# A change to a kernel

A Trainium2 kernel in Tile for eight cores. Each change is traced through the code before it is run; then its result is given, and at the end why.

## The reference

~~~python
import math
import jax, jax.numpy as jnp
from jax import lax
import numpy as np
D_MODEL = 1024
BATCH = 1
SEQ = 512
DEPTH = 1
CHUNK = 64
Q_BLOCK = 128
FOX_HEADS = 8
FOX_HEAD_DIM = 64
FOX_WIDTH = FOX_HEADS * FOX_HEAD_DIM
DIFF_HEADS = 4
DIFF_HALF_DIM = 64
DIFF_HEAD_DIM = 2 * DIFF_HALF_DIM
DIFF_WIDTH = DIFF_HEADS * DIFF_HEAD_DIM
MIX_WIDTH = FOX_WIDTH + DIFF_WIDTH
IN_COLS = 3 * FOX_WIDTH + FOX_HEADS + 3 * DIFF_WIDTH
PEER_HEADS = 8
PEER_N_KEYS = 128
PEER_N_EXPERTS = PEER_N_KEYS * PEER_N_KEYS
PEER_HALF_DIM = 128
PEER_QUERY_DIM = 2 * PEER_HALF_DIM
PEER_TOPK = 16
PEER_TOKEN_BLOCK = 128
RMS_EPS = 1e-6
kernel_name = "hybrid_fox_diffattn_peer_block"
def _rmsnorm(x, g):
    xf = x.astype(jnp.float32)
    y = xf * lax.rsqrt(jnp.mean(xf * xf, axis=-1, keepdims=True) + RMS_EPS)
    return (y * g.astype(jnp.float32)).astype(x.dtype)
def _alibi_slopes(n):
    return jnp.asarray([2.0 ** (-8.0 * (i + 1) / n) for i in range(n)], dtype=jnp.float32)
def _sweep(body, n_blocks):
    out = lax.map(body, jnp.arange(n_blocks))
    nb, b, h, qb, dv = out.shape
    return out.transpose(1, 0, 3, 2, 4).reshape(b, nb * qb, h * dv)
def _forgetting_attention(q, k, v, log_f):
    seq = q.shape[2]
    scale = FOX_HEAD_DIM ** -0.5
    c = jnp.cumsum(log_f, axis=-1)
    key_pos = jnp.arange(seq)
    def body(i):
        start = i * Q_BLOCK
        qb = lax.dynamic_slice_in_dim(q, start, Q_BLOCK, axis=2)
        cq = lax.dynamic_slice_in_dim(c, start, Q_BLOCK, axis=2)
        t = start + jnp.arange(Q_BLOCK)
        logits = (jnp.einsum('bhqd,bhkd->bhqk', qb, k).astype(jnp.float32) * scale
                  + (cq[..., :, None] - c[..., None, :]))
        mask = key_pos[None, :] <= t[:, None]
        p = jax.nn.softmax(jnp.where(mask, logits, -jnp.inf), axis=-1)
        return jnp.einsum('bhqk,bhkd->bhqd', p.astype(v.dtype), v)
    return _sweep(body, seq // Q_BLOCK)
def _differential_attention(q1, k1, q2, k2, v, lam, lambda_init, subln_g):
    seq = q1.shape[2]
    scale = DIFF_HALF_DIM ** -0.5
    slopes = _alibi_slopes(DIFF_HEADS)
    key_pos = jnp.arange(seq)
    def body(i):
        start = i * Q_BLOCK
        q1b = lax.dynamic_slice_in_dim(q1, start, Q_BLOCK, axis=2)
        q2b = lax.dynamic_slice_in_dim(q2, start, Q_BLOCK, axis=2)
        t = start + jnp.arange(Q_BLOCK)
        dist = jnp.abs(t[:, None] - key_pos[None, :]).astype(jnp.float32)
        alibi = -slopes[:, None, None] * dist[None]
        mask = (key_pos[None, :] // CHUNK) <= (t[:, None] // CHUNK)
        l1 = jnp.einsum('bhqd,bhkd->bhqk', q1b, k1).astype(jnp.float32) * scale + alibi
        l2 = jnp.einsum('bhqd,bhkd->bhqk', q2b, k2).astype(jnp.float32) * scale + alibi
        a1 = jax.nn.softmax(jnp.where(mask, l1, -jnp.inf), axis=-1)
        a2 = jax.nn.softmax(jnp.where(mask, l2, -jnp.inf), axis=-1)
        attn = a1 - lam * a2
        o = jnp.einsum('bhqk,bhkd->bhqd', attn.astype(v.dtype), v)
        return _rmsnorm(o, subln_g) * (1.0 - lambda_init)
    return _sweep(body, seq // Q_BLOCK)
def _peer(xn, w_q, sub_keys, u_tab, v_tab):
    b, s, d = xn.shape
    blocks = xn.reshape(-1, PEER_TOKEN_BLOCK, d)
    def body(xb):
        q = (xb @ w_q).reshape(PEER_TOKEN_BLOCK, PEER_HEADS, 2, PEER_HALF_DIM)
        sc = jnp.einsum('thpd,hpkd->thpk', q, sub_keys).astype(jnp.float32)
        s1, i1 = lax.top_k(sc[:, :, 0], PEER_TOPK)
        s2, i2 = lax.top_k(sc[:, :, 1], PEER_TOPK)
        cand = (s1[..., :, None] + s2[..., None, :]).reshape(PEER_TOKEN_BLOCK, PEER_HEADS, -1)
        cidx = (i1[..., :, None] * PEER_N_KEYS + i2[..., None, :]).reshape(PEER_TOKEN_BLOCK, PEER_HEADS, -1)
        top_s, pos = lax.top_k(cand, PEER_TOPK)
        eidx = jnp.take_along_axis(cidx, pos, axis=-1)
        g = jax.nn.softmax(top_s, axis=-1).astype(xb.dtype)
        u_sel = jnp.take(u_tab, eidx, axis=0)
        hid = jax.nn.gelu(jnp.einsum('thkd,td->thk', u_sel, xb), approximate=False) * g
        v_sel = jnp.take(v_tab, eidx, axis=0)
        return jnp.einsum('thk,thkd->td', hid, v_sel)
    return lax.map(body, blocks).reshape(b, s, d)
def setup_float32(seed: int = 0) -> dict:
    key = jax.random.key(0)
    ks = jax.random.split(key, 17)
    f32 = jnp.float32
    n = lambda k, shape, sc: jax.random.normal(k, shape, f32) * sc
    return {
        "x": n(ks[0], (BATCH, SEQ, D_MODEL), 1.0),
        "norm1_g": 1.0 + n(ks[1], (DEPTH, D_MODEL), 0.02),
        "w_in": n(ks[2], (DEPTH, D_MODEL, IN_COLS), D_MODEL ** -0.5),
        "b_f": 2.5 + n(ks[3], (DEPTH, FOX_HEADS), 0.5),
        "lambda_q1": n(ks[4], (DEPTH, DIFF_HALF_DIM), 0.1),
        "lambda_k1": n(ks[5], (DEPTH, DIFF_HALF_DIM), 0.1),
        "lambda_q2": n(ks[6], (DEPTH, DIFF_HALF_DIM), 0.1),
        "lambda_k2": n(ks[7], (DEPTH, DIFF_HALF_DIM), 0.1),
        "subln_g": 1.0 + n(ks[8], (DEPTH, DIFF_HEAD_DIM), 0.02),
        "w_out": n(ks[9], (DEPTH, MIX_WIDTH, D_MODEL), MIX_WIDTH ** -0.5),
        "norm2_g": 1.0 + n(ks[10], (DEPTH, D_MODEL), 0.02),
        "peer_w_q": n(ks[11], (DEPTH, D_MODEL, PEER_HEADS * PEER_QUERY_DIM), D_MODEL ** -0.5),
        "peer_sub_keys": n(ks[12], (DEPTH, PEER_HEADS, 2, PEER_N_KEYS, PEER_HALF_DIM), PEER_HALF_DIM ** -0.5),
        "peer_u": n(ks[13], (DEPTH, PEER_N_EXPERTS, D_MODEL), D_MODEL ** -0.5),
        "peer_v": n(ks[14], (DEPTH, PEER_N_EXPERTS, D_MODEL), 0.5),
        "final_g": 1.0 + n(ks[15], (D_MODEL,), 0.02),
    }
def reference_float32(x, norm1_g, w_in, b_f, lambda_q1, lambda_k1, lambda_q2, lambda_k2,
              subln_g, w_out, norm2_g, peer_w_q, peer_sub_keys, peer_u, peer_v, final_g):
    b, s, _ = x.shape
    split_pts = np.cumsum([FOX_WIDTH, FOX_WIDTH, FOX_WIDTH, FOX_HEADS, DIFF_WIDTH, DIFF_WIDTH])
    h = x
    for layer in range(DEPTH):
        xn = _rmsnorm(h, norm1_g[layer])
        proj = xn @ w_in[layer]
        qa, ka, va, fa, qb, kb, vb = jnp.split(proj, split_pts, axis=-1)
        heads_a = lambda t: t.reshape(b, s, FOX_HEADS, FOX_HEAD_DIM).transpose(0, 2, 1, 3)
        log_f = jax.nn.log_sigmoid((fa + b_f[layer]).astype(jnp.float32)).transpose(0, 2, 1)
        out_a = _forgetting_attention(heads_a(qa), heads_a(ka), heads_a(va), log_f)
        heads_b = lambda t: t.reshape(b, s, DIFF_HEADS, DIFF_HEAD_DIM).transpose(0, 2, 1, 3)
        qb_h, kb_h, vb_h = heads_b(qb), heads_b(kb), heads_b(vb)
        lambda_init = 0.8 - 0.6 * math.exp(-0.3 * layer)
        lam = (jnp.exp(jnp.sum(lambda_q1[layer].astype(jnp.float32) * lambda_k1[layer].astype(jnp.float32)))
               - jnp.exp(jnp.sum(lambda_q2[layer].astype(jnp.float32) * lambda_k2[layer].astype(jnp.float32)))
               + lambda_init)
        out_b = _differential_attention(
            qb_h[..., :DIFF_HALF_DIM], kb_h[..., :DIFF_HALF_DIM],
            qb_h[..., DIFF_HALF_DIM:], kb_h[..., DIFF_HALF_DIM:],
            vb_h, lam, lambda_init, subln_g[layer])
        mixed = jnp.concatenate([out_a, out_b], axis=-1)
        h = h + mixed @ w_out[layer]
        hn = _rmsnorm(h, norm2_g[layer])
        h = h + _peer(hn, peer_w_q[layer], peer_sub_keys[layer], peer_u[layer], peer_v[layer])
    return _rmsnorm(h, final_g)
_drawn_inputs = setup_float32
def setup_float32(seed=0):
    import zlib
    import numpy as np
    out = dict(_drawn_inputs(seed))
    spreads = {}
    factors = {}
    for name, (base, spread) in spreads.items():
        noise = np.random.default_rng([zlib.crc32(name.encode()), seed]).standard_normal(out[name].shape)
        drawn = base * np.exp(spread * noise) if base else spread * noise
        out[name] = __import__('jax').numpy.asarray(drawn.astype(out[name].dtype))
    for name, factor in factors.items():
        out[name] = (out[name] * factor).astype(out[name].dtype)
    return out
def setup_inputs():
    return {k: jnp.asarray(v).astype(jnp.bfloat16) for k, v in setup_float32(0).items()}
def reference(**inputs):
    out = reference_float32(**{k: v.astype(jnp.float32) for k, v in inputs.items()})
    return jax.tree.map(lambda v: v.astype(jnp.bfloat16), out)
~~~

## The kernel

This version passes the check below. Parts that the changes do not touch are left out, as marked.

~~~python
from concourse import mybir
import concourse.bass as bass
import ml_dtypes
from contextlib import ExitStack
import numpy as np
ALU = mybir.AluOpType
AF = mybir.ActivationFunctionType
# ... lines 8 to 13 stand in the diff
ALL = [list(range(8))]
RECTS = ((0, 1, 16), (1, 2, 8), (2, 4, 5), (4, 8, 3), (8, 16, 1))
NCAND = sum((b - a) * n for a, b, n in RECTS)
def input_shard_spec():
    s = ("core_a", "core_b", "hbm")
    return {
# ... lines 20 to 27 left out
def _consts():
    bf = ml_dtypes.bfloat16
    t = np.arange(128)
    tri = np.where(t[None, :] >= t[:, None], -8.0, 0.0).astype(np.float32)
# ... lines 32 to 38 left out
    exp8 = (s[None, :] == np.arange(8)[:, None]).astype(bf)
    dbias = np.zeros((8, 128, 768), np.float32)
    for r in range(8):
        head, par = r // 2, r % 2
        slope = 2.0 ** (-2 * (head + 1))
        for tile, off, n in ((par, 0, 256), (3 - par, 256, 512)):
# ... lines 45 to 47 left out
            dbias[r, :, off:off + n] = np.where(k // 64 <= q // 64, b, NEG)
# ... lines 49 to 52 left out
    cb[0:8, 256:384] = exp8
    return dict(cb=cb, tri=tri, m2=m2, sel=sel.astype(bf), dbias=dbias)
def kernel(tc, ins, outs):
    with tc.manual_schedule():
        _kernel(tc, ins, outs)
def _kernel(tc, ins, outs):
    nc = tc.nc
    V, S, T, P = nc.vector, nc.scalar, nc.tensor, nc.gpsimd
    dram = {k: nc.inline_tensor(v, name="c_" + k) for k, v in _consts().items()}
    X = mybir.AxisListType.X
    stack = ExitStack()
    block = {}
    def open_exchanges(dsts):
        stack.close()
        block["cc"] = stack.enter_context(tc.collective(replica_groups=ALL, shared_outs=dsts, sems=len(dsts)))
        block["n"] = 0
# ... lines 69 to 75 left out
    AG = "R p f -> S p R f"
    with tc.sbuf_pool(name="sb", bufs=1) as sb, tc.psum_pool(name="ps", bufs=1) as ps:
        cnt = [0]
        def bank(tag="a", bufs=4, shape=(128, 512), dt=F32):
            cnt[0] += 1
            return ps.tile(list(shape), dt, name=f"ps{cnt[0]}", tag=tag, bufs=bufs)
        def f2(name, shape=(128, 512), dt=F32):
            cnt[0] += 1
            return sb.tile(list(shape), dt, name=f"{name}_{cnt[0]}", tag="f2", bufs=8)
        def big(name, shape=(128, 8, 512)):
            return sb.tile(list(shape), BF, name=name, tag="t8", bufs=4)
        def small(name, n, dt=F32, bufs=4):
            cnt[0] += 1
            return sb.tile([128, n], dt, name=f"{name}_{cnt[0]}", tag=name, bufs=bufs)
# ... lines 90 to 97 stand in the diff
        for i, k in enumerate(("lambda_q1", "lambda_k1", "lambda_q2", "lambda_k2")):
            nc.sync.dma_start(lamr[:, i, :], ins[k][0:1, :].to_broadcast([128, 64]))
        rows = sb.tile([8, 128], BF, name="rows")
        P.dma_start(rows[:], ins["norm1_g"][0].rearrange("(k p) -> k p", p=128))
        pid = nc.sync.partition_id()
        warm = sb.tile([128, 512], BF, name="warm")
        V.memset(warm[:], 0.0)
        ones = sb.tile([128, 128], BF, name="ones")
        V.memset(ones[:], 1.0)
        def keep_warm(n):
            junk = bank("g", 2)
            for _ in range(n):
                T.matmul(junk[:], lhsT=ones[:], rhs=warm[:], start=True, stop=True)
        keep_warm(5)
        ident, neg, exp8 = cb[:, 0:128], cb[:, 128:256], cb[0:8, 256:384]
        rows2 = sb.tile([2, 128], BF, name="rows2")
        P.dma_start(rows2[0:1, :], ins["norm2_g"][0:1, :])
        P.dma_start(rows2[1:2, :], ins["subln_g"][0:1, :])
        fg8 = sb.tile([8, 128], BF, name="fg8")
        P.dma_start(fg8[:], ins["final_g"].rearrange("(k p) -> k p", p=128))
        W = sb.tile([128, 8, 577], BF, name="W", tag="w9", bufs=2)
        w = ins["w_in"][0]
        tri = sb.tile([128, 128], F32, name="tri")
        dmask = sb.tile([128, 768], F32, name="dmask", tag="eq", bufs=1)
# ... lines 122 to 132 stand in the diff
        skT = sb.tile([128, 256], BF, name="skT")
        nc.sync.dma_start(skT[:], ins["peer_sub_keys"][0, 0].rearrange("a k c -> (a k) c"), transpose=True)
        UT = [sb.tile([128, 8, 512], BF, name=f"UT{r}", tag="uv", bufs=5) for r in range(4)]
        def load_u(r):
            nc.sync.dma_start(UT[r][:], ins["peer_u"][0][r * 512:(r + 1) * 512, :], transpose=True)
        load_u(0)
# ... lines 139 to 141 left out
        def load_wq():
            V.memset(wod[:, :, 0:1], 0.0)
            V.memset(wq[:, :, 0:1], 0.0)
            nc.sync.dma_start(wod[:], ins["w_out"][0][512:1024, :].rearrange("(h p) c -> p h c", p=128))
            nc.sync.dma_start(wq[:], ins["peer_w_q"][0].rearrange("(k p) c -> p k c", p=128))
        sel = sb.tile([128, 8, 128], BF, name="sel")
        m2 = sb.tile([128, 128], F32, name="m2")
        Vt = [sb.tile([128, 4, 1024], BF, name=f"Vt{r}", tag="uv", bufs=5) for r in range(4)]
        def load_v(r):
            for j in range(4):
                i = r * 4 + j
                nc.sync.dma_start(Vt[r][:, j, :], ins["peer_v"][0][i * 128:(i + 1) * 128, :])
# ... lines 154 to 156 left out
        onef = sb.tile([128, 128], F32, name="onef")
        V.memset(onef[:], 1.0)
        vv = sb.tile([128, 4, 256], BF, name="vv")
        V.memset(vv[:, :, 0:64], 1.0)
        epst = sb.tile([128, 1], F32, name="epst")
        V.memset(epst[:], EPS)
        pv = V.partition_id()
        def rstd_of(out, src, scale):
            S.activation(out, src, AF.Ln, bias=epst[0:out.shape[0], :], scale=scale)
# ... lines 166 to 172 stand in the diff
        rbp = bank("s", 2)
        rb = f2("rb")
        xg = big("xg")
        def gain(k):
            V.tensor_scalar(xg[:, k, :], xT[:, k, :], gcol[:, k:k + 1], None, ALU.mult)
        def square(k, eng):
            if eng is S:
                S.activation(sq[:, k, :], xT[:, k, :], AF.Square)
            else:
                eng.tensor_tensor(sq[:, k, :], xT[:, k, :], xT[:, k, :], ALU.mult)
# ... lines 183 to 186 left out
        for k in range(8):
            if k < 4:
                square(k, S)
            elif k < 6:
                square(k, V)
        iotj = sb.tile([128, 128, 16], BF, name="iotj")
        P.iota(iotj[:], [[1, 128], [0, 16]], base=0, channel_multiplier=0, allow_small_or_imprecise_dtypes=True)
# ... lines 194 to 224 stand in the diff
        zf = sb.tile([128, 4], F32, name="zf")
        V.tensor_copy(rc[:], rcp[:, 0:4])
        V.tensor_tensor(zf[:], pf[:, 0:4], rc[:], ALU.mult)
        V.tensor_scalar(zf[:], zf[:], bfc[:, 0:1], None, ALU.add)
        az = sb.tile([128, 4], F32, name="az")
        V.scalar_tensor_tensor(az[:], zf[:], -1.0, zf[:], ALU.mult, ALU.max)
# ... lines 231 to 251 stand in the diff
        V.tensor_tensor(kd[:], pdk[:], rb[:], ALU.mult)
        qd = sb.tile([128, 2, 128], BF, name="qd")
        sl0 = (pv % 2) * 128
# ... lines 255 to 330 stand in the diff
            ops[h] = op, oz
        def fox_norm(h):
# ... lines 333 to 359 stand in the diff
        hnT = big("hnT")
        rs2 = sb.tile([128, 4], F32, name="rs2")
        rc2 = sb.tile([128, 4], F32, name="rc2")
        qhi = sb.tile([128, 2, 2, 256], BF, name="qhi")
        qlo = sb.tile([128, 2, 2, 256], BF, name="qlo")
        def project(h):
            hl = slice(h * 256, (h + 1) * 256)
            hp = [bank(), bank()]
            for r in range(8):
                for t in range(2):
                    T.matmul(hp[t][:, 0:128], lhsT=wof[t * 64:(t + 1) * 64, r, :], rhs=exg[h][t * 64:(t + 1) * 64, r, 0:128],
                             start=(r == 0), stop=False)
            for t in range(2):
                for r in range(8):
                    if (r % 2 if h == 0 else 1 - r % 2) == t:
                        T.matmul(hp[t][:, 0:128], lhsT=wod[:, r // 2, :], rhs=exg[h][:, r, 128:256], start=False, stop=(r >= 6))
                tl = slice(h * 256 + t * 128, h * 256 + (t + 1) * 128)
                V.tensor_tensor(hs[:, tl], hp[t][:, 0:128], xT[:, bass.ds(pv, 1), tl].rearrange("p a f -> p (a f)"), ALU.add)
            V.tensor_scalar(hgx[h][:, 0:256], hs[:, hl], gcol[:, 8:9], None, ALU.mult)
            hsq = sb.tile([128, 256], BF, name=f"hsq{h}")
            S.activation(hsq[:], hs[:, hl], AF.Square)
            sp2 = bank("g", 2)
            for t in range(2):
                T.matmul(sp2[:, t:t + 1], lhsT=hsq[:, t * 128:(t + 1) * 128], rhs=ones[:, 0:1], start=True, stop=True)
            V.tensor_copy(hgx[h][:, 256:258], sp2[:, 0:2])
            V.tensor_tensor(hgx[h][:, 258:260], sp2[:, 0:2], hgx[h][:, 256:258], ALU.subtract)
            exchange(hgT[:, h], hgx[h][:], AG)
        rbps, qps = {}, {}
        def renorm_a(h):
            cl = slice(2 * h, 2 * h + 2)
            V.tensor_reduce(rs2[:, cl], hgT[:, h, :, 256:260].rearrange("p r (a c) -> p c r a", a=2), mybir.AxisListType.XY, ALU.add)
            rstd_of(rs2[:, cl], rs2[:, cl], 1.0 / 1024)
            dgs = f2("dgs", (128, 2, 128))
            for t in range(2):
                V.tensor_scalar(dgs[:, t, :], identf[:], rs2[:, 2 * h + t:2 * h + t + 1], None, ALU.mult)
            rbps[h] = dgs
        def queries(h):
            hl = slice(h * 256, (h + 1) * 256)
            dgs = rbps[h]
            rbp2 = bank("g", 2)
            qps[h] = qp = bank("a", 4, (128, 2, 256))
            for p in range(2):
                for k in range(8):
                    T.matmul(qp[:, p, :], lhsT=wq[:, k, p * 128:(p + 1) * 128], rhs=hgT[:, h, k, 0:256], start=(k == 0), stop=(k == 7))
                if p == 0:
                    for t in range(2):
                        T.matmul(rbp2[:, t * 128:(t + 1) * 128], lhsT=onef[:], rhs=dgs[:, t, :], start=True, stop=True)
            hn = sb.tile([128, 256], BF, name=f"hn{h}")
            V.scalar_tensor_tensor(hn[:], hs[:, hl], gcol[:, 8:9], rbp2[:, 0:256], ALU.mult, ALU.mult)
            exchange(hnT[:, :, hl], hn[:], AG)
# ... lines 410 to 452 stand in the diff
        project(1)
        renorm_a(0)
        queries(0)
        renorm_a(1)
        queries_out(0)
        queries(1)
        V.tensor_scalar(rc2[:], rs2[:], 0.5, None, ALU.mult)
# ... lines 460 to 464 left out
        def scores(pair):
            sc = bank("s", 2, (128, 2, 2, 128))
            scs.append(sc)
            for h in range(2):
                sl = slice(h * 128, (h + 1) * 128)
                for p in range(2):
                    T.matmul(sc[:, h, p, :], lhsT=qhi[:, pair, p, sl], rhs=skT[:, p * 128:(p + 1) * 128], start=True, stop=False)
                    T.matmul(sc[:, h, p, :], lhsT=qlo[:, pair, p, sl], rhs=skT[:, p * 128:(p + 1) * 128], start=False, stop=True)
        S.preload_act_table_set("gelu_and_others")
        st_ = [dict() for _ in range(4)]
        def route_a(qq):
            d = st_[qq]
            sc = scs[qq // 2][:, qq % 2]
            m = sb.tile([128, 2, 16], F32, name=f"m{qq}", tag="m", bufs=2)
            ix = sb.tile([128, 2, 16], U32, name=f"ix{qq}", tag="ix", bufs=2)
            tmp = sb.tile([128, 2, 128], F32, name=f"tm{qq}", tag="tm", bufs=2)
            for p in range(2):
                V.max(m[:, p, 0:8], sc[:, p, :])
            for p in range(2):
                V.match_replace(tmp[:, p, :], m[:, p, 0:8], sc[:, p, :], -BIG)
# ... lines 485 to 490 left out
            ca = small("ca", NCAND, bufs=2)
            ce = small("ce", NCAND, bufs=2)
            cd = sb.tile([128, 2, 16], F32, name=f"cd{qq}", tag="cd", bufs=2)
            def rects(eng, dst, src):
                o = 0
                for a, b, n in RECTS:
                    eng.tensor_tensor(dst[:, o:o + (b - a) * n].rearrange("p (a n) -> p a n", n=n),
                                      src[:, 0, a:b].unsqueeze(2).to_broadcast([128, b - a, n]),
                                      src[:, 1, 0:n].unsqueeze(1).to_broadcast([128, b - a, n]), ALU.add)
                    o += (b - a) * n
            rects(V, ca, m)
            V.tensor_scalar(cd[:, 0, :], ix[:, 0, :], 128.0, None, ALU.mult)
            V.tensor_copy(cd[:, 1, :], ix[:, 1, :])
            rects(P, ce, cd)
            tv = small("tv", 16, bufs=2)
            ti = small("ti", 16, U32, 2)
            ca2 = small("ca2", NCAND, bufs=2)
            V.max(tv[:, 0:8], ca[:])
            V.match_replace(ca2[:], tv[:, 0:8], ca[:], -BIG)
            V.max_index(ti[:, 0:8], tv[:, 0:8], ca[:])
            V.max(tv[:, 8:16], ca2[:])
            dd = sb.tile([128, 4, 16], F32, name=f"d{qq}", tag="d", bufs=2)
            V.max_index(ti[:, 8:16], tv[:, 8:16], ca2[:])
            V.tensor_scalar(dd[:, 0, :], tv[:], tv[:, 0:1], None, ALU.subtract)
            S.activation(dd[:, 1, :], dd[:, 0, :], AF.Tanh, scale=rc2[:, qq:qq + 1])
            tf = small("tf", 16, BF, 2)
            V.tensor_copy(tf[:], ti[:])
            eq = sb.tile([128, NCAND, 16], BF, name=f"eq{qq}", tag="eqb", bufs=1)
            V.tensor_tensor(eq[:], iotc[:], tf[:].unsqueeze(1).to_broadcast([128, NCAND, 16]), ALU.is_equal)
            ep = sb.tile([128, NCAND, 16], F32, name=f"ep{qq}", tag="eq", bufs=1)
            P.tensor_tensor(ep[:], eq[:], ce[:].unsqueeze(2).to_broadcast([128, NCAND, 16]), ALU.mult)
            z = small("z", 2, bufs=2)
            pk = sb.tile([128, 3, 16], BF, name=f"pk{qq}", tag="pk", bufs=2)
            V.tensor_scalar(dd[:, 2, :], dd[:, 1, :], -1.0, 1.0, ALU.mult, ALU.add)
            V.reciprocal(dd[:, 2, :], dd[:, 2, :])
            V.scalar_tensor_tensor(dd[:, 3, :], dd[:, 1, :], 1.0, dd[:, 2, :], ALU.add, ALU.mult, accum_out=z[:, 0:1])
            V.reciprocal(z[:, 1:2], z[:, 0:1])
            V.tensor_scalar(pk[:, 2, :], dd[:, 3, :], z[:, 1:2], None, ALU.mult)
# ... lines 529 to 538 left out
        def send_routes(qq):
            tp = bank("g", 2, (128, 4, 128), BF)
# ... lines 541 to 544 left out
            exchange(own[:].rearrange("p a b -> p (a b)"), pkT[:], "R (w k) (S u) -> S (R k) (w u)", True, sizes=dict(u=16, k=16))
            st_[qq]["own"] = own
        def onehots(qq):
            own = st_[qq]["own"]
            def bc(i):
                return own[:, i, :].unsqueeze(1).to_broadcast([128, 128, 16])
            AB = sb.tile([128, 2, 128, 16], BF, name=f"AB{qq}", tag="w9", bufs=2)
# ... lines 552 to 554 left out
            V.tensor_tensor(A, A, bc(2), ALU.mult)
            st_[qq]["AB"] = (A, B)
        def gates(qq, cs):
            A, B = st_[qq]["AB"]
            if 0 in cs:
                st_[qq]["Gs"] = sb.tile([128, 128, 16], BF, name=f"Gs{qq}", tag="Gs", bufs=2)
            Gs = st_[qq]["Gs"]
            for c in cs:
                gp = bank("g", 2, (128, 4, 128))
                for u in range(4):
                    T.matmul(gp[:, u, :], lhsT=B[:, :, c * 4 + u], rhs=A[:, :, c * 4 + u], start=True, stop=True)
                S.activation(Gs[:, :, c * 4:(c + 1) * 4], gp[:].rearrange("p u i -> p i u"), AF.Copy)
            if 3 in cs:
                Gr = Grs[qq]
                exchange(Gr[:], Gs[:].rearrange("p (c i) u -> p c (i u)", c=8), "R p S f -> S p R f", True)
                st_[qq]["Gr"] = Gr
        hid = [big("hid0"), big("hid1")]
        def hidden(i):
            hh = bank()
            for k in range(8):
                T.matmul(hh[:], lhsT=UT[i // 4][:, k, (i % 4) * 128:(i % 4 + 1) * 128], rhs=hnT[:, k, :], start=(k == 0), stop=(k == 7))
            S.activation(hid[i // 8][:, i % 8, :], hh[:], AF.Gelu)
        def gate_hidden(qq, z):
            gv = st_[qq]["Gr"][:].rearrange("p R (i u) -> p i R u", u=16)
            hv = hid[z][:, :, qq * 128:(qq + 1) * 128].rearrange("p i (R u) -> p i R u", R=8)
            V.tensor_tensor(hv, hv, gv[:, z * 8:(z + 1) * 8], ALU.mult)
        def residual():
            htp = bank()
            for qq in range(4):
                T.transpose(htp[:, qq * 128:(qq + 1) * 128], hs[:, qq * 128:(qq + 1) * 128], identf[:])
            hts = f2("hts")
            S.activation(hts[:], htp[:], AF.Copy)
            exchange(hown[:].rearrange("p a b -> p (a b)"), hts[:], "R (S u) f -> S (R u) f", True, sizes=dict(u=16))
        def outputs(qq, half):
            sl = slice(qq * 128, (qq + 1) * 128)
            hl = slice(half * 512, (half + 1) * 512)
            if half == 0:
                st_[qq]["os"] = f2("os", (128, 1024), BF)
                st_[qq]["rv"] = rvs[qq]
            osb, rv = st_[qq]["os"], st_[qq]["rv"]
            ov = bank()
            for i in range(16):
                T.matmul(ov[:], lhsT=hid[i // 8][:, i % 8, sl], rhs=Vt[i // 4][:, i % 4, hl], start=(i == 0), stop=(i == 15))
            S.activation(osb[:, hl], ov[:], AF.Copy)
            if qq == 3:
                exchange(rv[:, hl], osb[:, hl], "R (S u) d -> S (R u) d", True, sizes=dict(u=16))
            elif half == 1:
                exchange(rv[:], osb[:], "R (S u) d -> S (R u) d", True, sizes=dict(u=16))
        def finish_a(qq):
            rv = st_[qq]["rv"]
            pr = bank("s", 2)
            for s in range(8):
                T.matmul(pr[:, 0:128], lhsT=sel[:, s, :], rhs=rv[:, s * 128:(s + 1) * 128], start=(s == 0), stop=(s == 7))
            h2 = small("h2", 128, bufs=2)
            V.tensor_tensor(h2[:], pr[:, 0:128], hown[:, qq, :], ALU.add)
            s2 = small("s2", 2, bufs=2)
            jk = small("jk", 128, bufs=2)
            S.activation(jk[:], h2[:], AF.Square, accum_out=s2[:, 0:1])
            st_[qq].update(h2=h2, s2=s2)
        def finish_b(qq):
            sl = slice(qq * 128, (qq + 1) * 128)
            h2, s2 = st_[qq]["h2"], st_[qq]["s2"]
            pm = bank("s", 2)
            T.matmul(pm[:, 0:1], lhsT=m2[:], rhs=s2[:, 0:1], start=True, stop=True)
            rstd_of(s2[:, 1:2], pm[:, 0:1], 1.0)
            y = small("y", 128, BF, 2)
            V.scalar_tensor_tensor(y[:], h2[:], s2[:, 1:2], fgs[:], ALU.mult, ALU.mult)
            yg = ygs[qq]
            exchange(yg[:], y[:], "R (s u) d -> S (R u) (s d)", sizes=dict(u=16))
# ... lines 624 to 643 stand in the diff
                if i in (3, 7, 11):
                    load_v(i // 4 + 1)
# ... lines 646 to 651 stand in the diff
        route_b(1)
        onehots(0)
        hid_range(8, 9)
        send_routes(1)
        gates(0, (0, 1))
        hid_range(9, 10)
# ... lines 658 to 671 left out
        S.preload_act_table_set("natural_log_exp_and_others")
# ... lines 673 to 703 left out
~~~

## The check

Each version is built for the chip and then run in the instruction-level simulator with its race detector on. The run must end, and the outputs must be finite and agree with the reference within bounds. A version can fail by a data race, a semaphore race, a deadlock, NaN or inf, wrong values, a read of memory that it has not written, or a refusal by the build. The simulator fills memory that was never written with NaN and refuses most reads of bytes that still belong to an earlier tile. Tile gives a tile its slot at its first write; tiles of one tag take their slots in the order in which the code first writes them, while other ready work may be reordered; a deadlock over slots is found when the kernel is built.

## Change 1, to the kernel above

~~~diff
--- before.py
+++ after.py
@@ -8,6 +8,7 @@
 BF = mybir.dt.bfloat16
 F32 = mybir.dt.float32
 U32 = mybir.dt.uint32
+F16 = mybir.dt.float16
 EPS = 1e-6
 BIG = 3e38
 NEG = -1e30
@@ -90,8 +91,8 @@
         xT = big("xT")
         cb = sb.tile([128, 384], BF, name="cb")
         S.dma_start(cb[:], dram["cb"][:, :])
+        S.dma_start(xT[:], ins["x"][0], transpose=True)
         S.preload_act_table_set("natural_log_exp_and_others")
-        S.dma_start(xT[:], ins["x"][0], transpose=True)
         bfc = sb.tile([128, 1], BF, name="bfc")
         nc.sync.dma_start(bfc[:], ins["b_f"][0:1, :].to_broadcast([128, 1]))
         lamr = sb.tile([128, 4, 64], BF, name="lamr")
@@ -122,11 +123,10 @@
         def load_w(*parts):
             for o, src, n in parts:
                 nc.sync.dma_start(W[:, :, o:o + n], w[:, bass.ds(src, n)].rearrange("(k p) c -> p k c", p=128))
-        load_w((0, pid * 64, 64), (64, pid * 64 + 512, 64), (576, pid + 1536, 1))
+        load_w((576, pid + 1536, 1), (0, pid * 64, 64), (64, pid * 64 + 512, 64), (256, (pid // 2) * 128 + 2056, 128))
         nc.sync.dma_start(tri[:], dram["tri"][:, :])
-        load_w((256, (pid // 2) * 128 + 2056, 128), (128, (pid // 2) * 128 + 1544, 128), (384, pid * 64 + 1024, 64))
+        load_w((128, (pid // 2) * 128 + 1544, 128), (384, pid * 64 + 1024, 64), (448, (pid // 2) * 128 + 2568, 128))
         nc.sync.dma_start(dmask[:], dram["dbias"][bass.ds(pid, 1)].rearrange("a p f -> (a p) f"))
-        load_w((448, (pid // 2) * 128 + 2568, 128))
         wof = sb.tile([128, 8, 128], BF, name="wof")
         for t in range(2):
             nc.sync.dma_start(wof[t * 64:(t + 1) * 64], ins["w_out"][0][0:512, :].rearrange("(h p) c -> p h c", p=64))
@@ -166,7 +166,7 @@
             S.activation(out, out, AF.Exp, scale=-0.5)
         pt = bank("s", 2)
         T.matmul(pt[:, 0:8], lhsT=rows[:], rhs=ident[0:8, 0:8], start=True, stop=True)
-        keep_warm(9)
+        keep_warm(13)
         gcol = sb.tile([128, 10], F32, name="gcol")
         V.tensor_copy(gcol[:, 0:8], pt[:, 0:8])
         sq = big("sq")
@@ -194,31 +194,39 @@
         iotc = sb.tile([128, NCAND, 16], BF, name="iotc")
         P.iota(iotc[:], [[1, NCAND], [0, 16]], base=0, channel_multiplier=0, allow_small_or_imprecise_dtypes=True)
         pqk = bank()
+        pf = bank("g", 2)
+        def forget(ks):
+            for k in ks:
+                for tt in range(4):
+                    T.matmul(pf[:, tt:tt + 1], lhsT=xg[:, k, tt * 128:(tt + 1) * 128], rhs=W[:, k, 576:577], start=(k == 0),
+                             stop=(k == 7), skip_group_check=True)
         def qk(ks):
             for k in ks:
                 T.matmul(pqk[:], lhsT=W[:, k, 0:128], rhs=xg[:, k, :], start=(k == 0), stop=(k == 7))
         def sums(ks):
             for k in ks:
-                T.matmul(rbp[:], lhsT=ones[:], rhs=sq[:, k, :], start=(k == 0), stop=(k == 7))
-        sums((0, 1))
-        qk(range(5))
-        sums((2, 6, 4, 3, 5, 7))
-        qk(range(5, 8))
-        pf = bank("g", 2)
-        for tt in range(4):
-            for k in range(8):
-                T.matmul(pf[:, tt:tt + 1], lhsT=xg[:, k, tt * 128:(tt + 1) * 128], rhs=W[:, k, 576:577], start=(k == 0), stop=(k == 7))
+                T.matmul(rbp[:], lhsT=ones[:], rhs=sq[:, k, :], start=(k == 0), stop=(k == 4))
+        forget((0, 1))
+        sums((0,))
+        forget((2, 3))
+        sums((1,))
+        forget((4, 5))
+        sums((6, 2))
+        forget((6, 7))
+        qk(range(3))
+        sums((3, 7, 5, 4))
+        qk(range(3, 8))
         rstd_of(rb[:], rbp[:], 1.0 / 1024)
         identf = sb.tile([128, 128], F32, name="identf")
-        def project_in(o):
-            p = bank()
-            for k in range(8):
+        def project_in(p, o, ks=range(8)):
+            for k in ks:
                 T.matmul(p[:], lhsT=W[:, k, o:o + 128], rhs=xg[:, k, :], start=(k == 0), stop=(k == 7))
-            return p
+        pdk, pdq = bank(), bank()
+        project_in(pdk, 256, (0, 1, 2))
         rcp = bank("g", 2)
         for t in range(4):
             T.matmul(rcp[:, t:t + 1], lhsT=rb[0:1, t * 128:(t + 1) * 128], rhs=onef[0:1, 0:1], start=True, stop=True)
-        pdk = project_in(256)
+        project_in(pdk, 256, range(3, 8))
         qT = sb.tile([64, 512], BF, name="qT")
         kT = sb.tile([64, 512], BF, name="kT")
         rc = sb.tile([128, 4], F32, name="rc")
@@ -231,21 +239,21 @@
         S.activation(az[:], az[:], AF.Exp, scale=-1.0)
         S.activation(az[:], az[:], AF.Ln, bias=1.0)
         V.tensor_tensor(qT[:], pqk[0:64, :], rb[0:64, :], ALU.mult)
-        lf = sb.tile([128, 7], F32, name="lf")
+        lf = sb.tile([128, 8], F32, name="lf")
         V.scalar_tensor_tensor(lf[:, 0:4], zf[:], 0.0, az[:], ALU.min, ALU.subtract)
-        V.tensor_scalar(lf[:, 4:5], lf[:, 0:1], -8.0, None, ALU.mult)
+        V.tensor_scalar(lf[:, 5:6], lf[:, 0:1], -8.0, None, ALU.mult)
         for i in (1, 2):
-            V.scalar_tensor_tensor(lf[:, 4 + i:5 + i], lf[:, i:i + 1], -8.0, lf[:, 3 + i:4 + i], ALU.mult, ALU.add)
+            V.scalar_tensor_tensor(lf[:, 5 + i:6 + i], lf[:, i:i + 1], -8.0, lf[:, 4 + i:5 + i], ALU.mult, ALU.add)
+        scratch = sb.tile([128, 2304], F32, name="scratch", tag="w9", bufs=2)
+        gate, cpr = scratch[:, 0:512], scratch[:, 512:1024]
+        for tt in range(4):
+            V.tensor_scalar(cpr[:, tt * 128:(tt + 1) * 128], tri[:], lf[:, tt:tt + 1], lf[:, 4 + tt:5 + tt] if tt else 0.0, ALU.mult, ALU.add)
         V.tensor_tensor(kT[:], pqk[64:128, :], rb[64:128, :], ALU.mult)
+        project_in(pdq, 128, (0, 1, 2, 3))
         cp = bank("s", 2)
-        for tt in range(4):
-            sl = slice(tt * 128, (tt + 1) * 128)
-            T.matmul(cp[:, sl], lhsT=lf[:, tt:tt + 1].to_broadcast([128, 128]), rhs=tri[:], start=True, stop=(tt == 0))
-            if tt:
-                T.matmul(cp[:, sl], lhsT=lf[:, 3 + tt:4 + tt].to_broadcast([128, 128]), rhs=onef[:], start=False, stop=True)
-        gate = f2("gate")
-        S.activation(gate[:], cp[:], AF.Copy)
-        pdq = project_in(128)
+        T.matmul(cp[:], lhsT=onef[:], rhs=cpr, start=True, stop=True)
+        project_in(pdq, 128, (4, 5, 6, 7))
+        S.activation(gate, cp[:], AF.Copy)
         pt2 = bank("g", 2)
         T.matmul(pt2[:, 0:2], lhsT=rows2[:], rhs=ident[0:2, 0:2], start=True, stop=True)
         kd = sb.tile([128, 512], BF, name="kd")
@@ -255,76 +263,89 @@
         sl1 = 384 - (pv % 2) * 128
         V.tensor_tensor(qd[:, 0, :], pdq[:, bass.ds(sl0, 128)], rb[:, bass.ds(sl0, 128)], ALU.mult)
         V.tensor_tensor(qd[:, 1, :], pdq[:, bass.ds(sl1, 128)], rb[:, bass.ds(sl1, 128)], ALU.mult)
-        def late_vectors():
+        sgcol = sb.tile([128, 1], F32, name="sgcol")
+        lamt = sb.tile([128, 1], F32, name="lamt")
+        lam = lamt[:, 0:1]
+        lj = scratch[:, 1024:1152].rearrange("p (a b) -> p a b", a=2)
+        l2 = sb.tile([128, 2], F32, name="l2")
+        def late_a():
             V.tensor_copy(gcol[:, 8:10], pt2[:, 0:2])
             V.tensor_scalar(sgcol[:], gcol[:, 9:10], 1.0 - 0.2, None, ALU.mult)
             for i in range(2):
                 V.tensor_tensor(lj[:, i, :], lamr[:, 2 * i, :], lamr[:, 2 * i + 1, :], ALU.mult)
-            V.tensor_reduce(l2[:], lj[:], X, ALU.add)
+            V.tensor_reduce(l2[:], lj, X, ALU.add)
             S.activation(l2[:], l2[:], AF.Exp)
-        sgcol = sb.tile([128, 1], F32, name="sgcol")
-        lamt = sb.tile([128, 1], F32, name="lamt")
-        lam = lamt[:, 0:1]
-        lj = sb.tile([128, 2, 64], F32, name="lj")
-        l2 = sb.tile([128, 2], F32, name="l2")
-        def values(tt, tag, bufs):
-            pvf = bank(tag, bufs)
+        def late_b():
+            V.scalar_tensor_tensor(lam, l2[:, 1:2], -(0.8 - 0.6), l2[:, 0:1], ALU.add, ALU.subtract)
+        ident16 = sb.tile([128, 128], F16, name="ident16")
+        V.tensor_copy(ident16[:], ident)
+        nb2 = {"a": 4, "s": 2, "g": 2}
+        fsp, fes, dsp, dps, dfs, dgs_, tps, pvs = {}, {}, {}, {}, {}, {}, {}, {}
+        pT0 = sb.tile([128, 3, 128], BF, name="pT0", tag="Gs", bufs=2)
+        pT1 = sb.tile([128, 4, 2, 128], BF, name="pT1", tag="Gs", bufs=2)
+        def val(tt, tag):
+            pvs[tt] = bank(tag, nb2[tag])
             for k in range(8):
-                T.matmul(pvf[:, 0:192], lhsT=xg[:, k, tt * 128:(tt + 1) * 128], rhs=W[:, k, 384:576], start=(k == 0), stop=(k == 7))
-            S.activation(vv[:, tt, 64:256], pvf[:, 0:192], AF.Copy, scale=rc[:, tt:tt + 1])
-        pT = sb.tile([128, 4, 512], BF, name="pT", tag="Gs", bufs=2)
-        fsp, fes, dsp, dfs = {}, {}, {}, {}
-        def fox_scores(tt, tag="a"):
+                T.matmul(pvs[tt][:, 0:192], lhsT=xg[:, k, tt * 128:(tt + 1) * 128], rhs=W[:, k, 384:576], start=(k == 0), stop=(k == 7))
+        def val_out(tt):
+            S.activation(vv[:, tt, 64:256], pvs[tt][:, 0:192], AF.Copy, scale=rc[:, tt:tt + 1])
+        def fox_scores(tt, tag):
             n = (tt + 1) * 128
-            fsp[tt] = sp = bank(tag, 4 if tag == "a" else 2)
+            fsp[tt] = sp = bank(tag, nb2[tag])
             T.matmul(sp[:, 0:n], lhsT=qT[:, tt * 128:n], rhs=kT[:, 0:n], start=True, stop=False, skip_group_check=True)
             T.matmul(sp[:, tt * 128:n], lhsT=ident, rhs=neg, start=False, stop=True, skip_group_check=True)
         def diff_scores(s_, n, tag):
             for c in range(2):
-                dsp[s_, c] = bank(tag, 4 if tag == "a" else 2)
+                dsp[s_, c] = bank(tag, nb2[tag])
                 T.matmul(dsp[s_, c][:, 0:n], lhsT=qd[c * 64:(c + 1) * 64, s_, :], rhs=kd[c * 64:(c + 1) * 64, 0:n], start=True, stop=True)
-        def fox_exp(tt):
+        def fox_max(tt):
             n = (tt + 1) * 128
             e = f2(f"ef{tt}")
             st = small("st", 4, bufs=8)
             V.tensor_tensor_reduce(out=e[:, 0:n], in0=fsp[tt][:, 0:n], in1=gate[:, 0:n], scale=-0.125, scalar=BIG, op0=ALU.add, op1=ALU.min,
                                    accum_out=st[:, 0:1])
+            fes[tt] = e, st
+        def fox_exp(tt):
+            n = (tt + 1) * 128
+            e, st = fes[tt]
             fes[tt] = pb = small("pb", 512, BF, 4)
             S.activation(pb[:, 0:n], e[:, 0:n], AF.Exp, scale=-1.0, bias=st[:, 0:1])
-        def diff_exp(s_, n, off, cs=(0, 1)):
-            for c in cs:
-                e = f2(f"ed{s_}{c}")
-                st = small("st", 4, bufs=8)
-                V.tensor_tensor_reduce(out=e[:, 0:n], in0=dsp[s_, c][:, 0:n], in1=dmask[:, off:off + n], scale=-0.125, scalar=BIG,
-                                       op0=ALU.add, op1=ALU.min, accum_out=st[:, 0:1])
-                S.activation(e[:, 0:n], e[:, 0:n], AF.Exp, scale=-1.0, bias=st[:, 0:1], accum_out=st[:, 1:2])
-                dfs[s_, c] = e, st
-        def fox_transpose(tt):
-            tp = bank("a", 4, (128, 4, 128), BF)
+        def diff_max(s_, c, n, off):
+            e = f2(f"ed{s_}{c}")
+            st = small("st", 4, bufs=8)
+            V.tensor_tensor_reduce(out=e[:, 0:n], in0=dsp[s_, c][:, 0:n], in1=dmask[:, off:off + n], scale=-0.125, scalar=BIG,
+                                   op0=ALU.add, op1=ALU.min, accum_out=st[:, 0:1])
+            dfs[s_, c] = e, st
+        def diff_exp(s_, c, n):
+            e, st = dfs[s_, c]
+            dps[s_, c] = p = f2(f"pd{s_}{c}", (128, 512), F16)
+            S.activation(p[:, 0:n], e[:, 0:n], AF.Exp, scale=-1.0, bias=st[:, 0:1], accum_out=st[:, 1:2])
+        def diff_scale(s_):
+            for c in range(2):
+                st = dfs[s_, c][1]
+                V.reciprocal(st[:, 2:3], st[:, 1:2])
+                dgs_[s_, c] = d = small("dg16", 128, F16, 4)
+                if c:
+                    V.tensor_tensor(st[:, 2:3], st[:, 2:3], lam, ALU.mult)
+                V.tensor_scalar(d[:], ident16[:], st[:, 2:3], None, ALU.mult)
+        def fox_transpose(tt, tp, o):
             for kb in range(tt + 1):
-                T.transpose(tp[:, kb, :], fes[tt][:, kb * 128:(kb + 1) * 128], ident)
-            V.tensor_copy(pT[:, 0:tt + 1, tt * 128:(tt + 1) * 128], tp[:, 0:tt + 1, :])
-        def diff_weights(s, n):
-            (e1, s1), (e2, s2) = dfs[s, 0], dfs[s, 1]
-            if s == 0:
-                V.scalar_tensor_tensor(lam, l2[:, 0:1], 0.8 - 0.6, l2[:, 1:2], ALU.add, ALU.subtract)
-            V.reciprocal(s1[:, 2:3], s1[:, 1:2])
-            V.reciprocal(s2[:, 2:3], s2[:, 1:2])
-            V.tensor_tensor(s2[:, 3:4], s2[:, 2:3], lam, ALU.mult)
-            V.tensor_scalar(e2[:, 0:n], e2[:, 0:n], s2[:, 3:4], None, ALU.mult)
-            pb = small("pb", 512, BF, 4)
-            V.scalar_tensor_tensor(pb[:, 0:n], e1[:, 0:n], s1[:, 2:3], e2[:, 0:n], ALU.mult, ALU.subtract)
-            return pb
+                T.transpose(tp[:, o + kb, :], fes[tt][:, kb * 128:(kb + 1) * 128], ident)
         exs = [sb.tile([128, 256], BF, name=f"exs{h}") for h in range(2)]
         exg = [sb.tile([128, 8, 256], BF, name=f"exg{h}", tag="Gr", bufs=4) for h in range(2)]
-        ops = {}
-        def fox_av(h):
-            ops[h] = op = bank()
-            last = 2 * h + 1
-            for kb in range(last + 1):
-                lo = max(kb, 2 * h) * 128
-                T.matmul(op[:, lo - h * 256:256], lhsT=vv[:, kb, 0:128], rhs=pT[:, kb, lo:h * 256 + 256], start=(kb == 0),
-                         stop=(kb == last), skip_group_check=True)
+        ops, pds, ods, rsds, osqs = {}, {}, {}, {}, {}
+        def fox_av(h, tag):
+            ops[h] = op = bank(tag, nb2[tag])
+            if h == 0:
+                T.matmul(op[:, 0:256], lhsT=vv[:, 0, 0:128], rhs=pT0[:, 0:2, :], start=True, stop=False, skip_group_check=True)
+                T.matmul(op[:, 128:256], lhsT=vv[:, 1, 0:128], rhs=pT0[:, 2, :], start=False, stop=True, skip_group_check=True)
+            else:
+                for kb in range(4):
+                    lo = 0 if kb < 3 else 1
+                    T.matmul(op[:, lo * 128:256], lhsT=vv[:, kb, 0:128], rhs=pT1[:, kb, lo:2, :], start=(kb == 0), stop=(kb == 3),
+                             skip_group_check=True)
+        def fox_inv(h):
+            op = ops[h]
             oz = sb.tile([128, 256], F32, name=f"oz{h}", tag="oz", bufs=1)
             S.activation(oz[64:128, 0:256], op[0:64, 0:256], AF.Ln)
             S.activation(oz[64:128, 0:256], oz[64:128, 0:256], AF.Exp, scale=-1.0)
@@ -333,27 +354,30 @@
             op, oz = ops[h]
             for t in range(2):
                 V.tensor_tensor(exs[h][t * 64:(t + 1) * 64, 0:128], op[64:128, t * 128:(t + 1) * 128], oz[64:128, t * 128:(t + 1) * 128], ALU.mult)
-        pds, ods, rsds = {}, {}, {}
-        def diff_transpose(s, n, pb, copy):
+        def diff_transpose(s_, n, tag):
+            tps[s_] = tp = bank(tag, nb2[tag], (128, 4, 128))
+            for kb in range(n // 128):
+                for c in range(2):
+                    T.matmul(tp[:, kb, :], lhsT=dps[s_, c][:, kb * 128:(kb + 1) * 128], rhs=dgs_[s_, c][:], start=(c == 0), stop=(c == 1))
+        def diff_out(s_, n):
             nb = n // 128
-            tp = bank("g", 2, (128, 4, 128), BF)
+            pds[s_] = pd = sb.tile([128, 4, 128], BF, name=f"pd{s_}", tag="pd", bufs=2)
+            V.tensor_copy(pd[:, 0:nb, :], tps[s_][:, 0:nb, :])
+        def diff_av(s_, n, tag):
+            nb = n // 128
+            ods[s_] = od = bank(tag, nb2[tag])
             for kb in range(nb):
-                T.transpose(tp[:, kb, :], pb[:, kb * 128:(kb + 1) * 128], ident)
-            pds[s] = pd = sb.tile([128, 4, 128], BF, name=f"pd{s}", tag="pd", bufs=2)
-            copy(pd[:, 0:nb, :], tp[:, 0:nb, :])
-        def diff_av(s, n):
-            nb = n // 128
-            ods[s] = od = bank()
-            for kb in range(nb):
-                T.matmul(od[:, 0:128], lhsT=vv[:, kb, 128:256], rhs=pds[s][:, kb, :], start=(kb == 0), stop=(kb == nb - 1))
-            osq = sb.tile([128, 128], BF, name=f"osq{s}")
-            S.activation(osq[:], od[:, 0:128], AF.Square)
-            ssp = bank("g", 2)
+                T.matmul(od[:, 0:128], lhsT=vv[:, kb, 128:256], rhs=pds[s_][:, kb, :], start=(kb == 0), stop=(kb == nb - 1))
+        def diff_square(s_, tag):
+            osq = sb.tile([128, 128], BF, name=f"osq{s_}")
+            S.activation(osq[:], ods[s_][:, 0:128], AF.Square)
+            osqs[s_] = ssp = bank(tag, nb2[tag])
             T.matmul(ssp[:, 0:128], lhsT=ones[:], rhs=osq[:], start=True, stop=True)
-            rsds[s] = rsd = sb.tile([128, 128], F32, name=f"rsd{s}")
-            rstd_of(rsd[:], ssp[:, 0:128], 1.0 / 128)
-        def diff_norm(s):
-            V.scalar_tensor_tensor(exs[s][:, 128:256], ods[s][:, 0:128], sgcol[:, 0:1], rsds[s][:], ALU.mult, ALU.mult)
+        def diff_rstd(s_):
+            rsds[s_] = rsd = sb.tile([128, 128], F32, name=f"rsd{s_}")
+            rstd_of(rsd[:], osqs[s_][:, 0:128], 1.0 / 128)
+        def diff_norm(s_):
+            V.scalar_tensor_tensor(exs[s_][:, 128:256], ods[s_][:, 0:128], sgcol[:, 0:1], rsds[s_][:], ALU.mult, ALU.mult)
         hs = f2("hs")
         hgx = [sb.tile([128, 260], BF, name=f"hgx{h}") for h in range(2)]
         hgT = big("hgT", (128, 2, 8, 260))
@@ -410,43 +434,71 @@
         def queries_out(h):
             S.activation(qhi[:, h], qps[h][:], AF.Copy)
             V.tensor_tensor(qlo[:, h], qps[h][:], qhi[:, h], ALU.subtract)
-        fox_scores(0)
+        fox_scores(0, "a")
         diff_scores(0, 256, "g")
-        fox_scores(1)
+        fox_scores(1, "a")
+        fox_max(0)
         fox_exp(0)
-        diff_exp(0, 256, 0)
+        diff_max(0, 0, 256, 0)
+        diff_exp(0, 0, 256)
+        diff_max(0, 1, 256, 0)
+        diff_exp(0, 1, 256)
+        fox_max(1)
         fox_exp(1)
-        values(0, "s", 2)
-        late_vectors()
-        values(1, "s", 2)
+        val(0, "s")
+        val(1, "s")
         diff_scores(1, 512, "a")
-        fox_transpose(0)
-        w0 = diff_weights(0, 256)
-        fox_transpose(1)
-        diff_exp(1, 512, 256, (0,))
-        diff_transpose(0, 256, w0, V.tensor_copy)
-        fox_av(0)
-        diff_exp(1, 512, 256, (1,))
-        fox_scores(2)
-        fox_scores(3)
-        diff_av(0, 256)
+        late_a()
+        val_out(0)
+        val_out(1)
+        diff_max(1, 0, 512, 256)
+        late_b()
+        diff_scale(0)
+        diff_exp(1, 0, 512)
+        tp0 = bank("a", 4, (128, 4, 128), BF)
+        fox_transpose(0, tp0, 0)
+        fox_transpose(1, tp0, 1)
+        V.tensor_copy(pT0[:], tp0[:, 0:3, :])
+        diff_transpose(0, 256, "a")
+        diff_out(0, 256)
+        diff_max(1, 1, 512, 256)
+        fox_av(0, "g")
+        diff_av(0, 256, "g")
+        fox_inv(0)
+        diff_square(0, "s")
+        fox_scores(2, "a")
+        fox_scores(3, "a")
         fox_norm(0)
-        fox_exp(2)
+        diff_rstd(0)
+        fox_max(2)
         diff_norm(0)
         open_exchanges([exg[0][:], exg[1][:], hgT[:, 0], hgT[:, 1], hnT[:, :, 0:256], hnT[:, :, 256:512]])
         exchange(exg[0][:], exs[0][:], AG)
         load_wq()
-        values(2, "a", 4)
-        values(3, "a", 4)
+        diff_exp(1, 1, 512)
+        fox_exp(2)
+        fox_max(3)
+        diff_scale(1)
         fox_exp(3)
-        w1 = diff_weights(1, 512)
-        fox_transpose(2)
-        diff_transpose(1, 512, w1, lambda o, i: S.activation(o, i, AF.Copy))
-        fox_transpose(3)
-        diff_av(1, 512)
-        fox_av(1)
+        val(2, "s")
+        val(3, "s")
+        val_out(2)
+        val_out(3)
+        diff_transpose(1, 512, "a")
+        tp2 = bank("a", 4, (128, 4, 128), BF)
+        fox_transpose(2, tp2, 0)
+        tp3 = bank("a", 4, (128, 4, 128), BF)
+        fox_transpose(3, tp3, 0)
+        diff_out(1, 512)
+        V.tensor_copy(pT1[:, 0:3, 0, :], tp2[:, 0:3, :])
+        V.tensor_copy(pT1[:, :, 1, :], tp3[:])
+        diff_av(1, 512, "g")
+        diff_square(1, "s")
+        fox_av(1, "g")
+        diff_rstd(1)
+        fox_inv(1)
+        diff_norm(1)
         fox_norm(1)
-        diff_norm(1)
         exchange(exg[1][:], exs[1][:], AG)
         V.tensor_copy(identf[:], ident)
         project(0)
@@ -624,20 +676,16 @@
             nc.sync.dma_start(outs[0][0][sl, :], yg[:])
         scores(0)
         scores(1)
+        fgp = bank("g", 2)
+        T.matmul(fgp[:, 0:128], lhsT=exp8, rhs=fg8[:], start=True, stop=True)
+        fgs = sb.tile([128, 128], F32, name="fgs")
+        S.activation(fgs[:], fgp[:, 0:128], AF.Copy)
         hown = sb.tile([128, 4, 128], F32, name="hown")
         owns = [sb.tile([128, 3, 16], BF, name=f"own{q}") for q in range(4)]
         Grs = [sb.tile([128, 8, 256], BF, name=f"Gr{q}", tag="Gr", bufs=4) for q in range(4)]
         rvs = [sb.tile([128, 1024], BF, name=f"rv{q}") for q in range(4)]
         ygs = [sb.tile([128, 1024], BF, name=f"yg{q}") for q in range(4)]
         flat = "p a b -> p (a b)"
-        open_exchanges([hown[:].rearrange(flat), owns[0][:].rearrange(flat), owns[1][:].rearrange(flat), Grs[0][:],
-                        owns[2][:].rearrange(flat), Grs[1][:], owns[3][:].rearrange(flat), rvs[0][:], Grs[2][:], rvs[1][:], Grs[3][:],
-                        ygs[0][:], rvs[2][:], ygs[1][:], rvs[3][:, 0:512], ygs[2][:], rvs[3][:, 512:1024], ygs[3][:]])
-        fgp = bank("g", 2)
-        T.matmul(fgp[:, 0:128], lhsT=exp8, rhs=fg8[:], start=True, stop=True)
-        fgs = sb.tile([128, 128], F32, name="fgs")
-        S.activation(fgs[:], fgp[:, 0:128], AF.Copy)
-        residual()
         def hid_range(a, b):
             for i in range(a, b):
                 hidden(i)
@@ -646,6 +694,10 @@
         route_a(0)
         hid_range(0, 5)
         route_b(0)
+        open_exchanges([hown[:].rearrange(flat), owns[0][:].rearrange(flat), owns[1][:].rearrange(flat), Grs[0][:],
+                        owns[2][:].rearrange(flat), Grs[1][:], owns[3][:].rearrange(flat), rvs[0][:], Grs[2][:], rvs[1][:], Grs[3][:],
+                        ygs[0][:], rvs[2][:], ygs[1][:], rvs[3][:, 0:512], ygs[2][:], rvs[3][:, 512:1024], ygs[3][:]])
+        residual()
         send_routes(0)
         route_a(1)
         hid_range(5, 8)
~~~

### Trace

**Step 1. Inventory, in the diff's order.**
- `F16` is added as a name.
- The `xT` DMA moves ahead of the table preload.
- `load_w` parts are regrouped; the column ranges of `W` stay the same.
- `keep_warm(13)` lengthens a run of matmuls into a `g` bank.
- `forget(ks)` replaces the `pf` loop: k is now outside tt, with `skip_group_check=True`. `sums` now stops at k == 4. `project_in` takes a bank and a k list.
- `lf` grows to 8 columns. `scratch` (tag `w9`) holds `gate`, `cpr` and `lj`. `cp` becomes one fp32 matmul.
- `lam` changes sign. `ident16`, `dg16` and F16 tiles in `f2` are new; `pT` becomes `pT0` and `pT1` (tag `Gs`).
- Max, exp, scale, transpose and av are split, with new bank tags.
- The main order is rewritten. `fgs` and `open_exchanges` change places relative to `residual`, `route_a(0)` and `route_b(0)`.

**Step 2. Loads and F16.** `F16` is set beside `F32` before any use. The `W` parts are 576, 0:64, 64:128, 256:384, then 128:256, 384:448, 448:576. Together they cover 0 to 577 once, so every later read has a writer.

**Step 3. The `sums` group.** Does `stop=(k == 4)` end the right matmul? The calls give k = 0; 1; 6, 2; 3, 7, 5, 4. The start is first, all eight values appear, and 4 is last. `rbp` has its own bank. The group is sound.

**Step 4. The `forget` group.** The question is whether four accumulations can stay open in one bank. The line is `T.matmul(pf[:, tt:tt + 1], ... start=(k == 0), stop=(k == 7), skip_group_check=True)` inside `for k in ks: for tt in range(4)`. `pf` is one [128,512] fp32 tile, one 2 KiB bank; columns 0 to 3 are four groups over the same 128 partitions.

First trip, k = 0:
- tt = 0 starts, clears the bank's bits, writes column 0 and sets its bit.
- tt = 1 starts and clears the whole bank again, column 0's bit included; only column 1's bit is then set.
- tt = 2 and tt = 3 do the same.

After k = 0 the four columns hold their data, but only column 3 has its bit set. The Trainium skill's PSUM page states that a `first_mm` matmul clears bits over the whole 2 KiB bank in the quadrants written, and that a later matmul without it overwrites where the bit is clear.

Trip k = 1, no start:
- tt = 0, 1, 2 find clear bits, so the k = 1 product replaces the k = 0 product and sets the bit.
- tt = 3 adds.

Trip k = 4 adds in all columns, and k = 7 likewise. Finally columns 0, 1 and 2 hold the sum over k = 1..7, while column 3 holds k = 0..7. The removed loop had tt outside, so each group finished before the next start, and a cleared bit no longer mattered. `skip_group_check=True` suppresses the simulator's objection to overlapping groups.

**Step 5. Where the loss goes.** `V.tensor_tensor(zf[:], pf[:, 0:4], rc[:], ALU.mult)` reads the columns. Tokens 0 to 383 have forget logits without input features 0 to 127. With `w_in` scaled by 1024^-0.5, the missing term has standard deviation near sqrt(128/1024) = 0.35. At a bias near 2.5 the log-sigmoid slope is about 0.08, so log f is off by about 0.03 per token. These errors accumulate along the cumulative sum and change the softmax weights, the residual and possibly expert choices. All values stay finite. Whether the bound is tight enough cannot be read from the page.

**Step 6. The gate sum.** Column 5 is -8·lf0, column 6 is -8·lf1 plus column 5, column 7 follows. For tt = 1, `lf[:, 4 + tt:5 + tt]` is column 5; for tt = 3, column 7. `cpr` is tri·lf plus the carry, and the `onef` matmul adds over partitions, equal to the old two matmuls. Column 4 is never read. fp32 with 512 columns fits one bank.

**Step 7. Lambda and the scaled transpose.** `late_b` gives (l2[1] - 0.2) - l2[0], which is -lam. `diff_scale` multiplies the second reciprocal by it, and the two `diff_transpose` matmuls add p1/z1 and -lam·p2/z2, with start at c = 0 and stop at c = 1, each kb finishing before the next start. Both operands are F16 and the output is fp32, so the operands are legal.

**Step 8. `pT0` and `pT1`.** `tp0` slots 0, 1, 2 hold (tt0,kb0), (tt1,kb0), (tt1,kb1). `fox_av(0)` uses slots 0:2 for 256 queries and slot 2 for the last 128. In `pT1`, kb 0..2 write both halves and kb 3 only the second; `lo = 1` at kb 3 avoids the unwritten part. The moving operand has three dims against a two-dim output of equal count; no skill rule printed here forbids that.

**Step 9. Banks and slots.** Tag `a` runs pqk, pdk, pdq, scores 0, scores 1, two of slot 1, tp0, tps0, scores 2, scores 3, tps1, tp2, tp3. Each reuse follows a reader written earlier: `diff_scores(1)` after `kd` and `qd`, `fox_scores(3)` after the copy into `pT0`, tp3 after `fox_max(2)`.

Tag `g` deserves a question: `pt2` is released by `late_a`, behind `diff_max(0, 1)` on V, and that needs the second slot-0 score bank. The first score bank is freed by `diff_max(0, 0)`, which precedes it on V and needs only the first scores. The second can therefore take that bank, so no cycle is forced. If slots only rotated, a cycle would form; the earlier version puts the same tiles and readers in the same order and builds, so rotation is excluded.

Tag `s`: val0 follows the Ln of `rbp`, val1 follows the gate copy, val3 follows `diff_rstd(0)`. `f2` takes its ninth tile, pd10, after `rb` and ef0 are finished. `st`, `pb` and `dg16` have 8, 4 and 4 uses for 8, 4 and 4 slots. `scratch` needs 9216 of the 9232 bytes that `W` takes in a `w9` slot.

**Step 10. The moved exchanges.** `residual` and `send_routes(0)` still follow `open_exchanges`. The body of `exchange` and lines 529 to 538 are left out, so nothing is concluded about them.

**Step 11. Forecast.** The one concrete fault is step 4, present on every schedule because PE matmuls run in program order. It yields finite wrong forget gates for three of the four token tiles. The remaining doubt is whether the bound catches an error of that size. Wrong values are expected.

Verdict before the run: it gives wrong values (chance of passing: 22 in 100).

### Result

The version gave wrong values.

~~~text
AssertionError: relative error 3.408821e-02 > 2e-2
assert 0.034088214431789304 < 0.02
~~~

## Trying a fix

Step 4 found it: in `pf`, the starts of `tt` = 1 to 3 clear the earlier columns' bits, dropping their k = 0 product. The relative error 3.408821e-02 against 2e-2 fits that finite loss. Only the bank's first matmul may start; no other printed group interleaves starts.

~~~diff
--- before.py
+++ after.py
@@ -199,5 +199,5 @@
             for k in ks:
                 for tt in range(4):
-                    T.matmul(pf[:, tt:tt + 1], lhsT=xg[:, k, tt * 128:(tt + 1) * 128], rhs=W[:, k, 576:577], start=(k == 0),
+                    T.matmul(pf[:, tt:tt + 1], lhsT=xg[:, k, tt * 128:(tt + 1) * 128], rhs=W[:, k, 576:577], start=(k == 0 and tt == 0),
                              stop=(k == 7), skip_group_check=True)
         def qk(ks):
~~~

The matmul for k = 0, `tt` = 0 clears the bank once. The other three columns find clear bits at k = 0 and overwrite; from k = 1 all four add, so each holds eight products. Bank use, order and instruction count stay the same. The remaining risk is a second numerical fault hidden under the first, for instance in the F16 weights, but the printed arithmetic of the gate and lambda agrees with the old one. Chance of passing: 92 in 100.

The patched version passed the check.

The run confirms that the single start is enough for the check; the patched version was not run on a chip. The patch cures the fault: each of the four columns now sums all eight k values. It adds no ordering and gives up nothing of the change, since `forget` still has k outside `tt`. The printed code shows no other place to mend.

## Why change 1 failed

The rule that decides the case is from the Trainium skill's PSUM page, measured on trn2: a start clears the written-bits, not the data, of the whole 2 KiB bank over the quadrants written, and a matmul without a start overwrites where the bit is clear.

Before the change `tt` ran outside k, so each column had all its products before the next start. On a chip the failing version would give the same wrong sums without an error.

The trace in hindsight. Step 4 decided it, by running k = 0 and k = 1 by hand. Recounts that hold: eight k values in `sums`, ending with 4; 9216 of 9232 bytes for `scratch`; `pd10` as ninth `f2` tile; 8, 4 and 4 uses of `st`, `pb`, `dg16`.

Step 5 left open whether the bound catches the loss; the result settles that it does. The patched version keeps the `g` bank order and the `lf`, lambda and `pT0`/`pT1` code, which supports steps 6 to 9 in the simulator. Step 10 rested on left-out lines. Step 1 misplaced one move: `fgs` and `open_exchanges` both still precede `residual`. `open_exchanges` and `residual` moved together behind `route_b(0)`, while `fgs` stayed ahead of `route_a(0)`.

To carry over. When a loop swap interleaves several accumulation groups in one PSUM bank, follow the written-bits through the first two trips: each start clears the whole bank over its quadrants, so none may come there while another group still has products to add. One start, on the first matmul of that bank and quadrant, serves groups on disjoint columns; groups in different quadrants may each have their own.
